# A change to a kernel

A Trainium2 kernel in raw Bass. Each change is traced through the code before it is run; then its result is given, and at the end why.

## The inputs

From the reference program:

~~~python
D_MODEL = 1024
BATCH = 1
SEQ = 1024
DEPTH = 1
A_HEADS = 4
A_HEAD_DIM = 64
A_WIDTH = A_HEADS * A_HEAD_DIM
A_DECAY_LORA = 64
A_ICL_LORA = 64
A_GATE_LORA = 128
A_LN_EPS = 64e-5
B_HEADS = 4
B_HEAD_DIM = 64
B_WIDTH = B_HEADS * B_HEAD_DIM
B_CONV = 4
B_CHUNK = 128
C_Q_HEADS = 8
C_KV_HEADS = 2
C_HEAD_DIM = 64
C_WIDTH = C_Q_HEADS * C_HEAD_DIM
C_KV_WIDTH = C_KV_HEADS * C_HEAD_DIM
WINDOW = 128
C_BLOCK = 128
N_BRANCH = 3
N_GROUPS = 4
EXPERTS_PER_GROUP = 8
N_EXPERTS = N_GROUPS * EXPERTS_PER_GROUP
TOP_K = 2
D_EXPERT = 512
MOE_BLOCK = 128
EPS = 1e-6
ADA_GATE_INIT = 0.5
A_SIZES = (A_WIDTH, A_WIDTH, A_WIDTH, A_DECAY_LORA, A_ICL_LORA, A_GATE_LORA)
A_SHIFT_WIDTH = sum(A_SIZES)
REST_SIZES = (B_WIDTH, B_WIDTH, B_WIDTH, B_WIDTH, B_HEADS, B_HEADS,
              C_WIDTH, C_KV_WIDTH, C_KV_WIDTH, N_BRANCH * D_MODEL)
N_IN = A_SHIFT_WIDTH + sum(REST_SIZES)
kernel_name = 'hybrid_rwkv7_mlstm_swa_hmoe_block'
~~~

The reference program's inputs, by name, type and shape:

~~~text
x: float32 [1, 1024, 1024]
c: float32 [1, 1024]
w_ada: float32 [1, 1024, 6144]
b_ada: float32 [1, 6144]
norm1_g: float32 [1, 1024]
norm2_g: float32 [1, 1024]
w_in: float32 [1, 1024, 5896]
mu_a: float32 [1, 1024]
w0_a: float32 [1, 256]
w2_a: float32 [1, 64, 256]
a0_a: float32 [1, 256]
a2_a: float32 [1, 64, 256]
g2_a: float32 [1, 128, 256]
kk_a: float32 [1, 256]
ka_a: float32 [1, 256]
rk_a: float32 [1, 4, 64]
lnx_g_a: float32 [1, 256]
lnx_b_a: float32 [1, 256]
conv_w_b: float32 [1, 4, 512]
conv_b_b: float32 [1, 512]
bi_b: float32 [1, 4]
bf_b: float32 [1, 4]
hn_g_b: float32 [1, 4, 64]
qn_g_c: float32 [1, 64]
kn_g_c: float32 [1, 64]
sink_c: float32 [1, 8]
w_br_a: float32 [1, 256, 1024]
w_br_b: float32 [1, 256, 1024]
w_br_c: float32 [1, 512, 1024]
w_out: float32 [1, 1024, 1024]
w_rg: float32 [1, 1024, 4]
b_rg: float32 [1, 4]
w_re: float32 [1, 1024, 32]
b_re: float32 [1, 32]
w_e_in: float32 [1, 32, 1024, 1024]
w_e_out: float32 [1, 32, 512, 1024]
~~~

## The kernel

This version passes the check below. Parts that the changes do not touch are left out, as marked.

~~~python
import concourse.bass as bass
from concourse import mybir
from contextlib import ExitStack
T, D = 1024, 1024
P = 128
NT, KT = T // P, D // P
H, N = 4, 64
CH = 8
NG, NE, TOPK, DE = 4, 32, 2, 512
CAP = 96
NX = (T * TOPK - 1) // CAP
NB = NE + NX
# ... lines 13 to 17 left out
def hybrid_block(nc, I, out, dram):
    f32, i32 = mybir.dt.float32, mybir.dt.int32
    ALU, ACT, AX = mybir.AluOpType, mybir.ActivationFunctionType, mybir.AxisListType.X
    ds, ts = bass.ds, bass.ts
    x1_d, xn_d, yslot_d, gates_d, ga_d, mods_d = dram
    ctx = ExitStack()
    with ctx:
        SB = ctx.enter_context(nc.sbuf_tensor("arena", [P, 52992], f32))[:, :]
        PS = [ctx.enter_context(nc.psum_tensor(f"bank{i}", [P, 512], f32))[:, :] for i in range(8)]
        sems = {}
        def sem(name):
            if name not in sems:
                sems[name] = ctx.enter_context(nc.semaphore(name))
            return sems[name]
        def view(off, *dims):
            n = 1
            for d in dims:
                n *= d
            v = SB[:, off:off + n]
            if len(dims) == 2:
                v = v.rearrange("p (a b) -> p a b", a=dims[0])
            if len(dims) == 3:
                v = v.rearrange("p (a b c) -> p a b c", a=dims[0], b=dims[1])
            return v
        G_AX, G_LF, G_Z, G_D, G_MR, G_ARGS, B_CLEARED = range(1, 8)
        G_F, G_ZT, G_ZM, G_MT = range(1, 5)
        F_B, F_A = 2 * NT, 4 * NT
# ... lines 45 to 57 stand in the diff
        ADA_W = [ADA[0], ADA[1], view(24576, 8, 512), RING[1]]
        QK = view(24576, 4, T)
        VO = view(28672, NT, 512)
        XP = [view(28672 + 2048 * i, 2, D) for i in range(4)]
# ... lines 62 to 65 left out
        TMP0 = 39296
        CS = view(TMP0, 2, 9, 129)
        KK = view(TMP0 + 2322, 2, T)
        BA = view(TMP0 + 4370, 2, T)
        TMP1 = TMP0 + 6418
        RAW = [view(TMP1, 1028), view(TMP1 + 1028, 1028)]
        at = [TMP1 + 2056]
        def small(*dims):
            n = 1
            for d in dims:
                n *= d
            v = view(at[0], *dims)
            at[0] += n
            assert at[0] <= 52992, at[0]
            return v
        ident, ones = small(P), small(P)
        msk = small(4, P)
        sU, U = msk[:, 0, :], msk[:, 1, :]
        dist = small(2, 2 * P)
        blk1 = small(P)
        hd2 = small(2)
        id64 = small(N)
        lvl = small(7, P)
        lnxg, lnxb, hng = small(256), small(256), small(256)
        w2a2 = small(256)
        g2s = small(256)
        wr = small(KT, 36)
        br = small(36)
        vecs = small(112)
# ... lines 95 to 99 left out
        w0c, a0c, kkc, kac, rkc = (vcol(2) for _ in range(5))
        cb, cw, cond, qkg = vcol(4), vcol(16), vcol(8), vcol(2)
        cw = cw.rearrange("p (j i) -> p j i", j=4)
        vrow = view(TMP0 + 1024, P)
        sh1, sc1, sh2, sc2 = small(8), small(8), small(8), small(8)
        sh2e, sc2e = small(8), small(8)
        kac1 = small(2)
        bif = small(8)
        sinkr, sinkb = small(8), small(8)
        ss, rstd = small(8), small(8)
# ... lines 110 to 118 stand in the diff
        c_mx, c_nm, c_es, c_sum = (view(TMP0 + 5120 + 8 * i, 8) for i in range(4))
        c_k = view(TMP0 + 5160, 2 * P)
        c_sq = view(TMP0, T)
        c_rs = [view(TMP0 + 1024, 512), view(TMP0 + 1536, 512)]
# ... lines 123 to 130 left out
        g_ax, g_lf, g_F, g_FL, g_Z, g_ZM = (btmp(32) for _ in range(6))
        g_M = btmp(H, 9)
        g_ml, g_dec, g_w, g_mt, g_int, g_emt, g_t = (btmp(32) for _ in range(7))
# ... lines 134 to 146 left out
        assert b0[0] <= TMP0
# ... lines 148 to 157 left out
        def atmp(*dims):
# ... lines 159 to 163 left out
            if 36864 < a0_[0] < TMP0 < a0_[0] + n:
# ... lines 165 to 167 left out
            assert a0_[0] <= TMP0 and (a0_[0] <= 28672 or n + a0_[0] > 28672)
            return v
        a_sm = atmp(H, 4, P)
        a_lo = [atmp(H, N) for _ in range(6)]
# ... lines 172 to 192 left out
        a_bv = acc[:, 256:512].rearrange("p (h n) -> p h n", h=H)
        a_y2 = acc[:, 0:256].rearrange("p (h n) -> p h n", h=H)
        a_sgt = view(TMP1 + 1812, 2)
        k_sq, k_tmp = RAW[0][:, 0:512], RAW[0][:, 512:1024]
        k_rn = [view(2048, 512), view(38680, 512), acc, dist.rearrange("p a n -> p (a n)")]
        b_hh_end, b_ms_end = view(7680, H, N), view(7680 + 256, H)
        GA = [HT[:, c] for c in range(KT)]
# ... lines 200 to 205 left out
        o_hT = view(TMP0 + 1024, KT, P)
        o_sq = view(TMP0, D)
        r_lg = view(TMP0 + 4370, NT, 36)
        r0_ = [TMP0 + 4370 + 288]
# ... lines 210 to 217 left out
        r_gmx, r_gsum, r_l1, r_l2, r_te, r_w1, r_w2 = (rtmp(NT) for _ in range(7))
# ... lines 219 to 224 left out
        r_cnt, r_nx, r_cum, r_ov, r_io = (rtmp(NE) for _ in range(5))
        r_i4, r_iP, r_tok = rtmp(NG), rtmp(P), rtmp(NT)
        r_own, r_over, r_div = (rtmp(NT, TOPK) for _ in range(3))
# ... lines 228 to 239 left out
        e_xs = [view(TMP0 + 2322 + D * s, D) for s in range(2)]
        e_xT = [view(TMP0 + KT * CAP * s, KT, CAP) for s in range(2)]
        e_h, e_hT, e_g = view(36864, 3, P), view(37248, 4, CAP), view(37632, 3, P)
        e_hTl = view(38784, 4, CAP)
        e_y = [view(38016, 768), view(TMP0 + 1536, 768)]
# ... lines 245 to 248 left out
        def bc(ap, n):
            return ap.unsqueeze(2).to_broadcast([ap.shape[0], ap.shape[1], n])
        def mm(o, l, r, start=True, stop=True):
            return nc.tensor.matmul(o, l, r, start=start, stop=stop)
        V, A, G, E = nc.vector, nc.scalar, nc.gpsimd, nc.tensor
        TT, TS, STT = V.tensor_tensor, V.tensor_scalar, V.scalar_tensor_tensor
        w_in = I["w_in"][0].rearrange("(k p) n -> p k n", p=P)
# ... lines 256 to 265 left out
        OFF_QK, OFF_VO, OFF_IF, OFF_QC, OFF_KC, OFF_G = 1024, 1536, 2048, 2056, 2568, 2824
# ... lines 267 to 273 left out
            vec_rows.append((vrow[n:n + src.shape[0], :], src))
            n += src.shape[0]
        for k, name in enumerate(("qn_g_c", "kn_g_c")):
            for a in range(2):
# ... lines 278 to 288 stand in the diff
            return [(w[:, :, :], w_in[:, :, (OFF_QK, OFF_VO)[r - 2]:(OFF_QK, OFF_VO)[r - 2] + 512])]
        slot_count = [0, 16]
        slot_target = []
        for r in range(4):
            slot_count[r % 2] += 16 * len(slot_loads(r))
            slot_target.append(slot_count[r % 2])
        s_slot = [sem("weights_slot0"), sem("weights_slot1")]
        fy_in = [(sem("fy_in0"), 0), (sem("fy_in1"), 0), (sem("xs0_in"), 16 * (NE // 2)), (sem("xs1_in"), 16 * (NE // 2))]
        m_in = [(sem("wide_in0"), 80), (sem("wide_in1"), 80), (s_slot[0], slot_target[2]), (s_slot[1], slot_target[3])]
        smalls = [
            (bif[:, 0:4], I["bi_b"].to_broadcast([P, 4])), (bif[:, 4:8], I["bf_b"].to_broadcast([P, 4])),
            (lnxg, I["lnx_g_a"].to_broadcast([P, 256])), (lnxb, I["lnx_b_a"].to_broadcast([P, 256])),
            (hng, I["hn_g_b"].rearrange("a h n -> a (h n)").to_broadcast([P, 256])),
# ... lines 302 to 304 left out
            (br[:, 0:4], I["b_rg"].to_broadcast([P, 4])), (br[:, 4:36], I["b_re"].to_broadcast([P, 32])),
            (sinkr, I["sink_c"].to_broadcast([P, CH])),
# ... lines 307 to 309 left out
        def _(sp):
            for i in range(4):
                sp.dma_start(XP[i], x_t[2 * i:2 * i + 2].rearrange("t p n -> p t n")).then_inc(sem(f"rows_in{i}"), 16)
            sp.wait_ge(sem("vecs_in"), 16 * len(vec_rows))
            def ada(i):
# ... lines 315 to 333 stand in the diff
            weights(1)
            for i in range(4, 8):
                ada(i)
            weights(2)
            ada(8)
            ada(9)
            weights(3)
            ada(10)
            ada(11)
            def columns(dst, o, c):
                sp.dma_start(dst, w_in[:, :, ds(o + P * c, P)]).then_inc(sem("fill_w"), 16)
            def fill_columns(f):
                sp.dma_start(FWS[f % 2], w_in[:, :, ds((0, OFF_G)[f // NT] + P * (f % NT), P)]).then_inc(s_fill[f % 2], 16)
# ... lines 347 to 360 left out
            sp.dma_start(FW, w_in[:, :, ds(OFF_G + 2 * D, P)]).then_inc(sem("small_in"), 16)
# ... lines 362 to 367 left out
            def weights_b(c):
                sp.dma_start(FWB, w_in[:, :, ds(OFF_G + D + P * c, P)]).then_inc(sem("fill_wb"), 16)
# ... lines 370 to 387 left out
            sp.wait_ge(sem("row_out"), 16 * 4)
            sp.dma_start(gt1, gates_d[0:1, :].to_broadcast([P, D])).then_inc(sem("gate_in"), 16)
            sp.dma_start(gtb, I["b_ada"][:, 2 * D:3 * D].to_broadcast([P, D])).then_inc(sem("gate_in"), 16)
            for dst, src in ((gt2, gates_d[1:2, :]), (gt2b, I["b_ada"][:, 5 * D:6 * D])):
                sp.dma_start(dst[0:CAP, :], src[:, 0:768].to_broadcast([CAP, 768])).then_inc(sem("gate_in"), 16)
                for t in range(3):
                    sp.dma_start(dst[CAP:P, ts(t, 256)], src[:, 768:D].to_broadcast([QT, 256])).then_inc(sem("gate_in"), 16)
# ... lines 395 to 400 left out
            for t in range(NT):
# ... lines 402 to 408 left out
                if t >= 2:
                    sp.wait_ge(sem(f"rows_st{t % 2}"), 16 * (t // 2))
                    sp.wait_ge(sem("x_norm"), NT + t - 1)
                    sp.wait_ge(sem("x_used"), NT + t - 1)
# ... lines 413 to 431 left out
            sp.wait_ge(sem("x_used"), 2 * NT)
# ... lines 433 to 476 left out
        def _(pool):
            chain = [0]
            def link(ins):
                chain[0] += 1
# ... lines 481 to 486 stand in the diff
            link(G.memset(msk, 1.0))
            for k, op in ((0, ALU.is_gt), (1, ALU.is_ge)):
                link(G.affine_select(out=msk[:, k, :], in_=msk[:, k, :], compare_op=op, fill=0.0, base=0,
                                pattern=[[1, P]], channel_multiplier=-1))
# ... lines 491 to 516 left out
            link(G.memset(dist[:, 0, 0:P], BIG))
            link(G.memset(KC[:, 0:P], 0.0))
            link(G.memset(VC[:, 0, :, 0:64], 0.0))
            link(G.memset(VC[:, :, :, 64:65], 1.0))
            link(G.memset(RAW[0][:, 0:3], 0.0))
# ... lines 522 to 527 stand in the diff
                    .then_inc(sem("slots_zero"), 16)
            pool.wait_ge(sem("c_normed"), 5)
            def staged(c):
                if c:
# ... lines 532 to 548 left out
            for c in range(NT):
                pool.wait_ge(sem("b_exp"), c + 1)
                G.tensor_tensor(b_e, b_e, U.unsqueeze(1).to_broadcast([P, H, P]), ALU.mult).then_inc(sem("b_masked"), 1)
# ... lines 552 to 564 left out
            def tmix(c, first=False):
# ... lines 566 to 572 left out
                for q in range(6):
                    for b in halves:
                        G.tensor_tensor(a_lo[q][b], a_sm[b, :, 0, b], lvl[b, q, b].unsqueeze(1).to_broadcast([N, H, N]),
# ... lines 576 to 589 left out
            for n in range(16):
                c = n % KT
                pool.wait_ge(sem("m_prod"), 4 * NT + n + 1)
                if n < KT:
# ... lines 594 to 600 left out
            G.iota(r_io, pattern=[[-1, NE]], base=NE, channel_multiplier=0, allow_small_or_imprecise_dtypes=True)\
                .then_inc(sem("setup_pool"), 1)
            pool.wait_ge(sem("setup_pool"), R_IOTA)
            G.iota(r_iP, pattern=[[1, P]], base=0, channel_multiplier=0, allow_small_or_imprecise_dtypes=True)\
                .then_inc(sem("setup_pool"), 1)
# ... lines 606 to 655 left out
                                            in_offset=bass.IndirectOffsetOnAxis(ap=ix[:, t:t + 1], axis=0))\
                        .then_inc(fy_in[t % 4][0], 16)
        @block.tensor
        def _(pe):
# ... lines 660 to 679 stand in the diff
                    if i > 4:
                        pe.wait_ge(sem("row"), (5, 10, 11).index(i) + 1)
                    ins = mm(PS[7][:, :], ones, acc)
                ins.then_inc(sem("ada_sum"), 1)
            def x_transposes(t):
# ... lines 685 to 688 left out
                for k in range(KT):
                    ins = E.transpose(PS[2 * (t % 2) + k // 4][:, ts(k % 4, P)], XB[t][:, ts(k, P)], ident)
                ins.then_inc(sem("x_used"), 1)
            for t in range(4):
# ... lines 693 to 705 stand in the diff
            def modulated(half, k):
                if k in K_ACT:
                    pe.wait_ge(sem("xT_a"), NT + len(K_ACT) * half + K_ACT.index(k) + 1)
                else:
                    pe.wait_ge(sem("xT_v"), 4 + len(K_DVE) * half + K_DVE.index(k) + 1)
            g = [0]
            def group(width, operands, ready=None):
# ... lines 713 to 715 left out
                for k in range(KT):
                    if ready is not None:
                        modulated(ready, k)
                    l, r = operands(k)
                    ins = mm(b[:, 0:width], l, r, k == 0, k == KT - 1)
                ins.then_inc(sem("proj"), 1)
# ... lines 722 to 730 stand in the diff
                        after(i)
            def c_norm(i):
                for half in range(2):
                    pe.wait_ge(sem("c_sq"), 2 * i + half + 1)
# ... lines 735 to 737 left out
            def after_q(i):
                if i:
                    c_norm(i - 1)
                if i >= 2:
                    ada(i + 2)
            by_channel(0, 4, after_q)
            pe.wait_ge(s_slot[1], slot_target[1])
            w1 = RING[1]
# ... lines 746 to 748 left out
            ada(6)
# ... lines 750 to 753 left out
            by_channel(2, 4, lambda i: ada(7 + i))
            pe.wait_ge(s_slot[1], slot_target[3])
            def gates(n):
                pe.wait_ge(sem("gates_dve"), (G_LF, G_Z, G_D, G_MR)[n])
                if n == 0:
                    mm(PS[6][:, 0:32], U, g_lf)
                    ins = mm(PS[6][:, 32:64], ones, g_lf)
                if n == 1:
                    ins = E.transpose(PS[7][0:32, 0:P], g_Z, ident)
                if n == 2:
                    ins = mm(PS[6][:, 64:96], ones[0:32, :], g_D[0:32, :])
# ... lines 765 to 767 left out
            for t in range(NT):
                group(512, lambda k: (HT[:, k, ts(t, P)], RING[1][:, k, :]))
                if t == 2:
                    ada(11)
# ... lines 772 to 833 left out
            def front(c):
# ... lines 835 to 841 left out
                mm(PS[0], ones[0:32, :], b_bd[0:32]).then_inc(sem("b_mu"), 1)
# ... lines 843 to 848 left out
            def lora(q):
                p, hs = q // 2, ts(q % 2, 512)
                if q == 0:
                    pe.wait_ge(sem("setup_act"), A_TANH)
# ... lines 853 to 1048 left out
            for k in range(KT):
                ins = mm(PS[2][:, 0:36], ones, r_lg[:, k, :], k == 0, k == KT - 1)
# ... lines 1051 to 1053 left out
            for n in range(16):
                if n >= 4:
                    pe.wait_ge(sem("m_prod"), 4 * NT + n - 3)
                for k in range(2):
                    ins = mm(PS[4 + n % 4], WA[:, k, ts(n % KT, P)], YT[k][:, ts(n // KT, 512)], k == 0, k == 1)
                ins.then_inc(sem("m_pair"), 1)
            pe.wait_ge(sem("merge_w"), 48)
            def transposes(t):
# ... lines 1062 to 1065 left out
                for k in range(KT):
                    ins = E.transpose(PS[4 + k // 4][:, ts(k % 4, P)], o_x[t % 2][:, ts(k, P)], ident)
                ins.then_inc(sem("x_used"), 1)
            def logits(t):
# ... lines 1070 to 1073 left out
                for k in range(KT):
                    ins = mm(PS[6][:, 0:36], o_hT[:, k, :], wr[:, k, :], k == 0, k == KT - 1)
                ins.then_inc(sem("r_mm"), 1)
            def ranks(t):
# ... lines 1078 to 1084 left out
                mm(o, ones, r_pre[:, t], False, True).then_inc(sem("r_rank"), 1)
# ... lines 1086 to 1090 left out
            def w_out_half(t, j, k0, k1):
                if t >= 2 and k0 == 0:
                    pe.wait_ge(sem("o_out"), 2 * (t - 2) + j + 1)
                for k in range(k0, k1):
                    ins = mm(PS[2 * (t % 2) + j], MP[t][:, ts(k, P)], WO[j][:, k, :], k == 0, k == KT - 1)
                if k1 == KT:
                    ins.then_inc(sem("o_mm"), 1)
            for t in range(NT):
# ... lines 1099 to 1102 left out
                w_out_half(t, 0, 0, KT)
# ... lines 1104 to 1108 left out
                w_out_half(t, 1, 2, KT)
# ... lines 1110 to 1117 left out
            mm(PS[5][:, 0:NE], ones, r_mem[:, (NT - 1) % 2], True, False)
            mm(PS[5][:, 0:NE], ones, r_pre[:, NT - 1], False, True).then_inc(sem("r_rank"), 1)
            table(NT - 1)
            pe.wait_ge(sem("router_dve"), COUNTS)
            def xT(e, s):
                for k in range(KT):
# ... lines 1124 to 1212 left out
        def _(act):
            chain = [0]
            def link(ins):
                chain[0] += 1
                ins.then_inc(sem("act_step"), 1)
                act.wait_ge(sem("act_step"), chain[0])
# ... lines 1219 to 1223 left out
            def x_out(t):
                act.wait_ge(sem("x_used"), t + 1)
                for j in range(1 if t < 4 else 2):
                    ins = A.activation(HT[:, 4 * j:4 * j + 4, ts(t, P)], PS[2 * (t % 2) + j].rearrange("p (k n) -> p k n", k=4), ACT.Copy)
                ins.then_inc(sem("xT_a"), 1)
            for t in range(4):
# ... lines 1230 to 1245 stand in the diff
                for k in K_ACT:
                    h = HT[:, k, ts(half, 512)]
                    A.activation(h, h, ACT.Identity, scale=sc1[:, k:k + 1], bias=sh1[:, k:k + 1]).then_inc(sem("xT_a"), 1)
            act.wait_ge(sem("setup_pool"), CONSTS)
# ... lines 1250 to 1263 left out
            def c_tile(dst, i):
                for half in range(2):
                    b = bank()
                    done(A.activation(dst[:, ts(half, 512)], b, ACT.Copy))
                if i:
                    c_root(i - 1)
                for half in range(2):
# ... lines 1271 to 1276 stand in the diff
                A.activation(rowb[0:1, :], PS[7][0:1, :], ACT.Copy).then_inc(sem("row"), 1)
                act.wait_ge(sem("row"), n + 1)
                act.dma_start(gates_d[n // 2:n // 2 + 1, ts(n % 2, 512)], rowb[0:1, :]).then_inc(sem("row_out"), 16)
            for i in range(4):
# ... lines 1281 to 1284 left out
            for t in range(NT):
                b = bank()
                A.activation(VC[:, t + 1, :, 0:64], b[:, 0:128].rearrange("p (a n) -> p a n", a=2), ACT.Copy)
                done(A.activation(gif[:, t, :], b[:, 128:136], ACT.Copy))
                if t == 0:
                    c_root(4)
            for i in range(4):
                if i >= 2:
                    act.wait_ge(sem("b_conv"), i - 1)
                for half in range(2):
                    b = bank()
                    done(A.activation(RAW[i % 2][:, ds(3 + 512 * half, 512)], b, ACT.Copy))
            row(2)
            def silu_qk(i):
                act.wait_ge(sem("b_conv"), i + 1)
                A.activation(QK[:, i], QK[:, i], ACT.Silu).then_inc(sem("b_silu"), 1)
            silu_qk(0)
            silu_qk(1)
            for t in range(NT):
                b = bank()
                A.activation(VO[:, t, 256:512], b[:, 256:512], ACT.Sigmoid)
                done(A.activation(VO[:, t, 0:256], b[:, 0:256], ACT.Copy))
                if t < 2:
                    silu_qk(2 + t)
                if t == 3:
                    row(3)
                    act.wait_ge(sem("row_out"), 64)
# ... lines 1312 to 1325 left out
            def filled(c, half):
# ... lines 1327 to 1329 left out
                A.activation(RAW[0][:, ds(3 + 512 * half, 512)], (PS[1], PS[7])[half], ACT.Copy).then_inc(sem("pa_out"), 1)
            def attn(c):
                act.wait_ge(sem("c_pT"), 4 * c + 2)
                A.activation(c_pT[:, 0:4, :], PS[2], ACT.Copy)
                A.activation(c_pT[:, 4:8, :], PS[3], ACT.Copy).then_inc(sem("c_pT_out_a"), 1)
# ... lines 1335 to 1338 left out
                A.activation(QC[:, :, ts(c, P)], PS[6].rearrange("p (i n) -> p i n", i=4), ACT.Copy).then_inc(sem("mix_done"), 1)
                if c < NT - 1:
                    filled(c + 1, 0)
            def keys(c):
                if c:
                    act.wait_ge(sem("b_scores"), c)
                A.activation(b_k, QK[:, 2:4, ts(c, P)], ACT.Copy, scale=N ** -0.5).then_inc(sem("b_k"), 1)
# ... lines 1346 to 1352 left out
            A.activation(PA[0:64, 6], PA[0:64, 6], ACT.Tanh).then_inc(sem("setup_act"), 1)
# ... lines 1354 to 1356 left out
            def mlstm_out(c):
                act.wait_ge(sem("mix_yT"), NT + c + 1)
                A.activation(QK[:, 0:2, ts(c, P)], PS[7][:, 256:512].rearrange("p (a n) -> p a n", a=2), ACT.Copy)\
                    .then_inc(sem("mix_done"), 1)
            def decays(c):
# ... lines 1362 to 1368 left out
                A.activation(a_sg, PA[:, 7, ts(c, P)], ACT.Copy).then_inc(sem("a_sg"), 1)
            for c in range(NT):
# ... lines 1371 to 1373 left out
                A.activation(b_kt, PS[3][:, 0:256], ACT.Copy).then_inc(sem("b_kt"), 1)
# ... lines 1375 to 1383 left out
                if c == 1:
                    act.wait_ge(sem("a_shift"), 8)
                    A.activation(PA[:, 7], PA[:, 7], ACT.Sigmoid).then_inc(sem("setup_act"), 1)
# ... lines 1387 to 1394 left out
                A.activation(ga_o[:, 0:512], PS[5], ACT.Copy).then_inc(sem("ga_out"), 1)
                if c < NT - 1:
                    keys(c + 1)
                else:
                    act.wait_ge(sem("setup_act"), A_GSIG)
# ... lines 1400 to 1407 left out
                A.activation(ga_o[:, 512:1024], PS[6], ACT.Copy).then_inc(sem("ga_out"), 1)
# ... lines 1409 to 1416 left out
            def y_out(c):
                act.wait_ge(sem("mix_yT"), 2 * NT + c + 1)
                A.activation(PA[:, 0:2, ts(c, P)], PS[0][:, 0:256].rearrange("p (a n) -> p a n", a=2), ACT.Copy)\
                    .then_inc(sem("mix_done"), 1)
            def tmix(c, first=False):
                act.wait_ge(sem("a_tr"), c + 1)
                A.activation(a_AZ[:, :, 0:N], PS[0][:, 0:256].rearrange("p (h n) -> p h n", h=H), ACT.Copy)
                A.activation(a_tok[:, 0, :], PS[0][:, 256:512], ACT.Copy)
                A.activation(a_tok[:, 1:3, :], PS[1].rearrange("p (a n) -> p a n", a=2), ACT.Copy).then_inc(sem("a_tok"), 1)
# ... lines 1426 to 1430 left out
                for q in range(1, 7):
                    act.wait_ge(sem("a_A1"), 6 * c + q)
                    if q < 6:
                        A.activation(a_A1[:, 0:2], PS[2][:, 0:128].rearrange("p (h n) -> p h n", h=2), ACT.Copy)
                        ins = A.activation(a_A1[:, 2:4], PS[5][:, 128:256].rearrange("p (h n) -> p h n", h=2), ACT.Copy)
                    else:
                        ins = A.activation(a_A1[halves[1]], PS[2][halves[1], 0:256].rearrange("p (h n) -> p h n", h=H), ACT.Copy)
# ... lines 1438 to 1441 left out
                A.activation(a_AZ[:, :, N:P], PS[5][:, 0:256].rearrange("p (h n) -> p h n", h=H), ACT.Copy).then_inc(sem("a_Zs"), 1)
                gate(c, 2, first)
                act.wait_ge(sem("a_WU"), c + 1)
                A.activation(a_WU, PS[2].rearrange("p (h n) -> p h n", h=H), ACT.Copy).then_inc(sem("a_WUs"), 1)
                act.wait_ge(sem("a_gb"), c + 1)
                A.activation(a_gt, PS[1][:, 256:512], ACT.Copy).then_inc(sem("a_sg"), 1)
# ... lines 1448 to 1454 left out
            for n in range(16):
                c, hs = n % KT, ts(n // KT, 512)
                act.wait_ge(m_in[c // 2][0], m_in[c // 2][1] + 16)
                A.activation(GA[c][:, hs], GA[c][:, hs], ACT.Sigmoid).then_inc(sem("m_sg"), 1)
            for t in range(NT):
# ... lines 1460 to 1468 left out
                act.wait_ge(sem("x_used"), NT + t + 1)
                A.activation(o_hT[:, 0:4, :], PS[4].rearrange("p (k n) -> p k n", k=4), ACT.Copy).then_inc(sem("xT_a"), 1)
# ... lines 1471 to 1476 left out
            def xT_out(e, s, ks=KT):
# ... lines 1478 to 1482 left out
            def modulate(e, s):
                act.wait_ge(sem("xs_used"), e + 1)
                for k in range(KT):
                    ins = A.activation(e_xT[s][:, k, :], e_xT[s][:, k, :], ACT.Identity, scale=sc2e[:, k:k + 1], bias=sh2e[:, k:k + 1])
                ins.then_inc(sem("e_xT"), 1)
            def silu(e, first=False):
# ... lines 1489 to 1491 left out
                for r in range(3):
                    ins = A.activation(e_g[:, r, :], E_GU[r][:, 0:P], ACT.Silu)
# ... lines 1494 to 1552 left out
        def _(dve):
            chain = [0]
            dsem = sem("dve_step")
            def link(ins):
                chain[0] += 1
                ins.then_inc(dsem, 1)
                dve.wait_ge(dsem, chain[0])
# ... lines 1560 to 1570 left out
            dve.wait_ge(sem("vecs_T"), 1)
            V.tensor_copy(vecs[:, 0:NV], PS[7][:, 0:NV]).then_inc(sem("setup_dve"), 1)
            dve.wait_ge(sem("setup_dve"), VECS)
            link(TS(qkg[:, 0:1], qkg[:, 0:1], N ** -0.5, None, ALU.mult))
            link(TS(kac1, kac, -1.0, 1.0, ALU.mult, ALU.add))
            def norms(n):
                dve.wait_ge(sem("x_ss"), n + 1)
                link(V.reciprocal(rstd[:, 4 * n:4 * n + 4], ss[:, 4 * n:4 * n + 4]))
                for t in range(4 * n, 4 * n + 4):
                    TS(XB[t], XB[t], rstd[:, t:t + 1], None, ALU.mult).then_inc(sem("x_norm"), 1)
            def x_out(t):
                dve.wait_ge(sem("x_used"), t + 1)
# ... lines 1583 to 1599 stand in the diff
            norms(0)
# ... lines 1601 to 1614 stand in the diff
            dve.wait_ge(sem("xT_v"), 4)
            for half in range(2):
                for k in K_DVE:
                    h = HT[:, k, ts(half, 512)]
                    TS(h, h, sc1[:, k:k + 1], sh1[:, k:k + 1], ALU.mult, ALU.add).then_inc(sem("xT_v"), 1)
            def c_norm(i):
                dst = QC[:, i] if i < 4 else KC[:, P:]
                g = qkg[:, 0:1] if i < 4 else qkg[:, 1:2]
                for half in range(2):
                    dve.wait_ge(sem("c_rs"), 2 * i + half + 1)
                    link(V.reciprocal(c_rs[half], c_rs[half]))
                    ins = STT(dst[:, ts(half, 512)], dst[:, ts(half, 512)], g, c_rs[half], ALU.mult, ALU.mult)
# ... lines 1627 to 1629 left out
            for i in range(4):
                c_norm(i)
                ada(4 + i)
            c_norm(4)
            ada(8)
            for i in range(4):
                dve.wait_ge(sem("proj_out"), 18 + 2 * i + 2)
                link(TS(QK[:, i], RAW[i % 2][:, 3:3 + T], cw[:, 3, i:i + 1], cb[:, i:i + 1], ALU.mult, ALU.add))
                for j in (2, 1, 0):
                    ins = STT(QK[:, i], RAW[i % 2][:, j:j + T], cw[:, j, i:i + 1], QK[:, i], ALU.mult, ALU.add)
# ... lines 1640 to 1642 left out
                if i < 3:
                    ada(9 + i)
            dve.wait_ge(sem("ada_sum"), 12)
# ... lines 1646 to 1649 left out
            link(TT(gif, gif, bif.unsqueeze(1).to_broadcast([P, NT, 8]), ALU.add))
            STT(g48(g_ax), gif[:, :, 4:8], -1.0, gif[:, :, 4:8], ALU.mult, ALU.max).then_inc(sem("gates_dve"), 1)
            dve.wait_ge(sem("gates_act"), G_LN)
            STT(g48(g_lf), gif[:, :, 4:8], 0.0, g48(g_t), ALU.min, ALU.subtract).then_inc(sem("gates_dve"), 1)
# ... lines 1654 to 1661 left out
            TS(g_D[0:32, :], ident[0:32, 0:32], g_cm[0:32, 127:128], None, ALU.mult).then_inc(sem("gates_dve"), 1)
# ... lines 1663 to 1675 left out
            TS(g_mr[0:32, :], g_cm[0:32, :], g_mc[0:32, 0:1], None, ALU.max).then_inc(sem("gates_dve"), 1)
# ... lines 1677 to 1683 left out
            def weighted(c):
                dve.wait_ge(sem("mix_staged"), NT + c + 1 if c else 1)
                TT(b_wv, b_v, bc(g_w[:, ts(c, 4)], 65), ALU.mult).then_inc(sem("b_wv"), 1)
                TT(b_bd[0:32], g_mr[0:32, :].unsqueeze(1).to_broadcast([32, H, P]), bc(ident[0:32, ts(c, 4)], P), ALU.mult)\
                    .then_inc(sem("b_bd"), 1)
            weighted(0)
            def attn_scored(c):
                dve.wait_ge(sem("c_scores"), c + 1)
                for i in range(4):
                    for a in range(2):
                        slope = 2.0 ** -(4 * a + i + 1)
                        ins = STT(c_sc[:, 2 * i + a, :], dist[:, 1 if c else 0, :], -slope,
# ... lines 1696 to 1699 left out
                TS(c_nm, c_mx, -1.0, None, ALU.mult)
# ... lines 1701 to 1708 left out
            def attn(c):
# ... lines 1710 to 1715 left out
                link(TT(PA[:, c], RAW[0][:, 2:2 + T], RAW[0][:, 3:3 + T], ALU.subtract))
                STT(PA[:, c], PA[:, c], mu[:, c:c + 1], RAW[0][:, 3:3 + T], ALU.mult, ALU.add).then_inc(sem("a_shift"), 1)
# ... lines 1718 to 1724 left out
            def middles(c):
                mid = CS[:, :, ds(c, 1), 64].rearrange("p a o -> p (a o)")
                TS(a_pb, mid, -KAPPA, None, ALU.mult)
                TS(a_nb, mid, KAPPA, None, ALU.mult)
                link(TT(a_sgt, CS[:, :, ds(c, 1), 128].rearrange("p a o -> p (a o)"), mid, ALU.subtract))
                TT(a_sgt, a_sgt, CS[:, :, ds(c + 1, 1), 64].rearrange("p a o -> p (a o)"), ALU.add).then_inc(sem("a_nb"), 1)
            def bonus_keys(c):
                for p in range(2):
                    ins = STT(a_rk[:, p, :], PA[:, p, ts(c, P)], rkc[:, p:p + 1], PA[:, 2 + p, ts(c, P)], ALU.mult, ALU.mult)
                ins.then_inc(sem("a_rk"), 1)
            def operands(c):
                cs = ts(c, P)
                dve.wait_ge(sem("a_e"), c + 1)
                STT(a_ar[:, :, 0, :], KK[:, :, cs], -1.0, a_e[:, :, 0:128], ALU.mult, ALU.mult)
# ... lines 1739 to 1741 left out
            def keyed(q):
# ... lines 1743 to 1745 left out
                for t in range(4 * h, 4 * h + 4):
                    ins = V.tensor_tensor_scan(out=CS[:, p, t, 1:129], data0=ones, data1=KK[:, p, ts(t, P)], initial=0.0,
                                               op0=ALU.mult, op1=ALU.add)
                link(ins)
                TS(KK[:, p, hs], PA[:, 2 + p, hs], kkc[:, p:p + 1], None, ALU.mult).then_inc(sem("a_kk"), 1)
                link(TS(k_tmp, BA[:, p, hs], kac[:, p:p + 1], kac1[:, p:p + 1], ALU.mult, ALU.add))
# ... lines 1752 to 1759 left out
            def mlstm(c):
# ... lines 1761 to 1763 left out
                for h in range(H):
                    ins = TS(b_e[:, h, :], PS[0][:, ts(h, P)], g_Z[:, ds(4 * c + h, 1)], 0.0, ALU.subtract, ALU.max)
# ... lines 1766 to 1784 left out
                for h in range(H):
                    a, p = h % 2, h // 2
                    rows = slice(64 * a, 64 * a + 64)
                    ins = STT(b_st[rows, p, :], b_st[rows, p, :], g_dec[rows, ds(4 * c + h, 1)], PS[7][rows, ds(65 * p, 65)],
# ... lines 1789 to 1800 left out
                lk(STT(b_d, b_h[:, :, 64], -1.0, b_h[:, :, 64], ALU.mult, ALU.max))
# ... lines 1802 to 1806 left out
                TS(b_ms, b_ms, 1.0 / N, EPS, ALU.mult, ALU.add).then_inc(sem("root_asked"), 1)
# ... lines 1808 to 1814 left out
                if 1 <= c <= 4:
                    dve.wait_ge(sem("a_ss"), c)
                    TS(k_rn[c - 1], PS[4], 1e-24, None, ALU.max).then_inc(sem("a_kkn"), 1)
# ... lines 1818 to 1831 left out
            def tmix(c, first=False):
# ... lines 1833 to 1836 left out
                idb = id64.unsqueeze(1).to_broadcast([P, H, N])
# ... lines 1838 to 1881 left out
                TT(a_qs, PS[4][:, 0:128].rearrange("p (a n) -> p a n", a=2), id64.unsqueeze(1).to_broadcast([P, 2, N]), ALU.add)
                for p in range(2):
                    ins = TS(a_gs[:, p, :], PS[5][:, ds(256 + 64 * p, N)], a_g[c % 2][:, p:p + 1], None, ALU.mult)
# ... lines 1885 to 1892 left out
                for h in range(H):
                    a, p = h % 2, h // 2
                    rows = slice(64 * a, 64 * a + 64)
                    ins = STT(a_st[rows, p, :], PS[3 + a][rows, ts(2 + p, N)], a_g[c % 2][rows, p:p + 1], a_gs[rows, p, :], ALU.mult, ALU.add)
# ... lines 1897 to 1905 left out
                lk(TS(a_m4, a_m4, -1.0 / N, None, ALU.mult))
# ... lines 1907 to 1909 left out
                root_by_act(TS(a_t4, a_t4, 1.0 / N, A_EPS, ALU.mult, ALU.add), ROOT_A + 1 + c)
# ... lines 1911 to 1923 left out
            for n in range(16):
                dve.wait_ge(sem("m_pair"), n + 1)
                dve.wait_ge(sem("m_sg"), 4 * NT + n + 1)
                ga = GA[n % KT][:, ts(n // KT, 512)]
# ... lines 1928 to 1934 left out
            def router(t):
                dve.wait_ge(sem("x_used"), NT + t + 1)
# ... lines 1937 to 1940 left out
                STT(r_lg[:, t, :], PS[6][:, 0:36], rstd[:, t:t + 1], br, ALU.mult, ALU.add).then_inc(sem("r_lg"), 1)
            def route(t):
# ... lines 1943 to 1945 left out
                link(STT(r_gx, lg, r_gmx[:, t:t + 1], r_i4, ALU.is_ge, ALU.mult))
                link(V.tensor_reduce(out=r_gv, in_=r_gx, axis=AX, op=ALU.max))
                link(TS(r_gm, r_i4, r_gv, -BIG, ALU.not_equal, ALU.mult))
# ... lines 1949 to 1974 left out
            dve.wait_ge(sem("setup_pool"), R_IOTAP)
# ... lines 1976 to 2001 left out
            TS(i_tab[:, 0:NE], PS[7][:, 0:NE], float(T), None, ALU.add).then_inc(sem("router_dve"), 1)
# ... lines 2003 to 2042 left out
            def blocks_table():
                TS(r_own, r_own, float(-NE), None, ALU.add).then_inc(sem("x_step"), 1)
                dve.wait_ge(sem("x_step"), 1)
                for a, (hot, into) in enumerate(((x_hot, x_in), (x_hot2, x_in2))):
                    TT(hot, r_iP.unsqueeze(1).to_broadcast([P, NT, P]), bc(r_rank[:, :, a], P), ALU.is_equal)
                    TT(into, r_iP[:, 0:NX].unsqueeze(1).to_broadcast([P, NT, NX]), bc(r_own[:, :, a], NX), ALU.is_equal)                        .then_inc(sem("x_step"), 1)
# ... lines 2049 to 2052 left out
                TS(i_tab[:, NE:NBP], PS[7][:, 0:NBP - NE], float(T), None, ALU.add).then_inc(sem("router_dve"), 1)
# ... lines 2054 to 2140 left out
            for t in range(NT):
# ... lines 2142 to 2144 left out
                STT(f_x[t], y1, w2[:, t:t + 1], f_x[t], ALU.mult, ALU.add).then_inc(sem("f_sum"), 1)
def kernel(**inputs):
# ... lines 2147 to 2150 left out
    arrays, I = {}, {}
    for name, a in inputs.items():
        a = np.ascontiguousarray(a)
        arrays[f"in_{name}"] = a
        I[name] = nc.dram_tensor(f"in_{name}", a.shape, mybir.dt.from_np(a.dtype), kind="ExternalInput").ap()
# ... lines 2156 to 2164 left out
~~~

## The check

Each version is built for the chip and then run in the instruction-level simulator with its race detector on. The run must end, and the outputs must be finite and agree with the reference within bounds. A version can fail by a data race, a semaphore race, a deadlock, NaN or inf, wrong values, a read of memory that it has not written, or a refusal by the build. The simulator fills memory that was never written with NaN and refuses most reads of bytes that still belong to an earlier tile.

## Change 1, to the kernel above

~~~diff
--- before.py
+++ after.py
@@ -45,13 +45,14 @@
         G_LN, G_DONE = range(1, 3)
         VECS, MOD1, WR_SHIFT, WR_SCALE, WR_BIAS = range(1, 6)
         TABLE, COUNTS, EXTRAS, X_TABLE = range(NT + 1, NT + 5)
-        IDENT, CONSTS, R_IOTA, R_IOTAP = range(1, 5)
-        COND, ADA_ROW0, ADA_ROW2, A_TANH, A_GSIG = range(1, 6)
+        IDENT, CONSTS, Q_TILE, _, _, _, R_IOTA, R_IOTAP = range(1, 9)
+        COND, ADA_ROW, _, _, _, A_TANH, A_GSIG = range(1, 8)
         K_ACT, K_DVE = (1, 4, 7), (0, 2, 3, 5, 6)
         HT_A, HT_V = NT + 2 * len(K_ACT), 4 + 2 * len(K_DVE)
         ROOT_A = NT
         Q_ROOTS = {3: 0, 5: 1}
         RING = [view(0, 8, 512), view(4096, 8, 512)]
+        QW = view(28672, 8, 512)
         HT = view(8192, KT, T)
         PA = view(16384, 8, T)
         ADA = [view(16384, 8, 512), view(20480, 8, 512)]
@@ -110,9 +111,10 @@
         gif = small(NT, 8)
         eps24 = small(1)
         rowb = VO[:, 6]
-        ada_r = [view(TMP0 + 5416, 512), view(TMP0 + 4096, 512)]
         acc = small(512)
-        acc3 = RAW[1][:, 512:1024]
+        ada_r = [view(TMP0 + 5416, 512), view(TMP0 + 4096, 512), acc, RAW[1][:, 512:1024]]
+        condb = view(TMP0 + 2400, 8, 32)
+        sel = small(1)
         c_sc = view(TMP0, 8, 2 * P)
         c_pT = view(TMP0 + 2048, 16, P)
         c_q = view(TMP0 + 4096, 4, P)
@@ -278,11 +280,9 @@
                 vec_rows.append((vrow[n + k:n + k + 1, N * a:N * a + N], I[name]))
         NV = n + 2
         def slot_loads(r):
-            w = RING[r % 2]
+            w = RING[r % 2] if r else QW
             if r == 0:
-                return [(w[:, :, P * i + N * a:P * i + N * a + N],
-                         w_in[:, :, OFF_QC + 256 * a + N * i:OFF_QC + 256 * a + N * i + N])
-                        for i in range(4) for a in range(2)]
+                return [(w[:, :, :], w_in[:, :, OFF_QC:OFF_QC + 512])]
             if r == 1:
                 return [(w[:, :, 0:256], w_in[:, :, OFF_KC:OFF_KC + 256]),
                         (w[:, :, 256:264], w_in[:, :, OFF_IF:OFF_IF + 8])]
@@ -315,19 +315,20 @@
                 if i == 4:
                     sp.wait_ge(sem("ada_sum"), 1)
                 if i >= 5:
-                    sp.wait_ge(sem("ada_acc"), 1 if i == 5 else i - 3)
+                    sp.wait_ge(sem("ada_acc" if i > 5 else "ada_sum"), i - 5 if i > 5 else 2)
                 dst = ADA_W[i] if i < 4 else ADA[i % 2]
                 loaded = s_slot[1] if i == 3 else sem("wide_in2") if i == 2 else sem(f"wide_in{i % 2}")
                 sp.dma_start(dst, w_ada[:, :, 512 * i:512 * i + 512]).then_inc(loaded, 16)
             def weights(r):
                 if r == 1:
-                    sp.wait_ge(sem("ada_acc"), 2)
+                    sp.wait_ge(sem("ada_sum"), 4)
                 if r >= 2:
                     sp.wait_ge(sem("proj"), (8, 18)[r - 2])
                 for dst, src in slot_loads(r):
                     sp.dma_start(dst, src).then_inc(s_slot[r % 2], 16)
             for i in range(4):
                 ada(i)
+            sp.wait_ge(sem("x_used"), 4)
             weights(0)
             for dst, src in smalls:
                 sp.dma_start(dst, src).then_inc(sem("small_in"), 16)
@@ -481,6 +482,9 @@
                 ins.then_inc(sem("pool_step"), 1)
                 pool.wait_ge(sem("pool_step"), chain[0])
             link(G.memset(ones, 1.0))
+            link(G.memset(sel, 0.0))
+            for c in range(4):
+                link(G.memset(sel[32 * c:32 * c + 1, :], 1.0))
             link(G.memset(ident, 0.0))
             G.affine_select(out=ident, in_=ident, compare_op=ALU.not_equal, fill=1.0, base=0,
                             pattern=[[-1, P]], channel_multiplier=1).then_inc(sem("setup_pool"), 1)
@@ -522,6 +526,11 @@
             link(G.memset(RAW[1][:, 0:3], 0.0))
             link(G.iota(i_tok, pattern=[[P, NT]], base=0, channel_multiplier=1))
             G.memset(eps24, 1e-24).then_inc(sem("setup_pool"), 1)
+            pool.wait_ge(s_slot[0], slot_target[0])
+            for i in range(4):
+                G.tensor_copy(RING[0][:, :, ts(i, P)].rearrange("p k (a n) -> p k a n", a=2),
+                              QW.rearrange("p k (a i n) -> p k a i n", a=2, i=4)[:, :, :, i])\
+                    .then_inc(sem("setup_pool"), 1)
             pool.wait_ge(sem("proj"), 8)
             for b in range(NE, NB):
                 pool.dma_start(ys_b[b].rearrange("p (a n) -> p a n", a=8), KC[0:CAP, 0:P].unsqueeze(1).to_broadcast([CAP, 8, P]))\
@@ -660,20 +669,26 @@
             pe.wait_ge(sem("setup_pool"), IDENT)
             pe.wait_ge(sem("vecs_in"), 16 * len(vec_rows))
             E.transpose(PS[7][:, 0:NV], vrow[0:NV, :], ident[0:NV, 0:NV]).then_inc(sem("vecs_T"), 1)
+            R_BANK = (PS[7], PS[5], PS[4], PS[7])
             def ada_row(i):
-                pe.wait_ge(sem(f"wide_in{i}"), 16)
-                for k in range(KT):
-                    ins = mm(PS[7 - i][0:1, :], cond[:, k:k + 1], ADA_W[i][:, k, :], k == 0, k == KT - 1)
+                pe.wait_ge(s_slot[1] if i == 3 else sem(f"wide_in{i}"), 16)
+                if i == 3:
+                    pe.wait_ge(sem("setup_act"), ADA_ROW)
+                for u in range(2):
+                    for c in range(4):
+                        ins = mm(R_BANK[i][32 * c:32 * c + 32, :], condb[:, 4 * u + c, :], ADA_W[i][:, 4 * u + c, :], u == 0, u == 1)
                 ins.then_inc(sem("ada_sum"), 1)
             def ada_columns(i):
-                pe.wait_ge(sem("setup_act"), ADA_ROW2 if i else ADA_ROW0)
+                pe.wait_ge(sem("setup_act"), ADA_ROW + i)
                 for q in range(4):
-                    mm(PS[6][:, 4 * i + q:4 * i + q + 1], ada_r[i // 2][0:1, ts(q, P)], ones[0:1, 0:1])
+                    ins = mm(PS[6][:, 4 * i + q:4 * i + q + 1], ada_r[i][:, ts(q, P)], sel)
+                if i == 3:
+                    ins.then_inc(sem("vecs_T"), 1)
             def ada(i):
-                pe.wait_ge(sem("ada_acc"), i // 2 + 1 if i < 4 else i - 1)
+                pe.wait_ge(sem("ada_acc"), i - 3)
                 if i % 6 < 4:
                     for q in range(4):
-                        ins = mm(PS[6][:, 4 * i + q:4 * i + q + 1], (acc3 if i == 3 else acc)[:, ts(q, P)], ones[:, 0:1])
+                        ins = mm(PS[6][:, 4 * i + q:4 * i + q + 1], acc[:, ts(q, P)], ones[:, 0:1])
                 else:
                     if i == 4:
                         pe.wait_ge(sem("setup_dve"), VECS)
@@ -693,13 +708,14 @@
                 x_transposes(t)
             pe.wait_ge(sem("setup_act"), COND)
             ada_row(0)
-            ada_row(2)
+            ada_row(1)
             for t in range(4, NT):
                 x_transposes(t)
-            ada_columns(0)
-            ada_columns(2)
-            ada(1)
-            ada(3)
+            for i in range(3):
+                ada_columns(i)
+                if i < 2:
+                    ada_row(i + 2)
+            ada_columns(3)
             pe.wait_ge(sem("setup_pool"), CONSTS)
             pe.wait_ge(sem("xT_a"), NT)
             pe.wait_ge(sem("xT_v"), 4)
@@ -722,9 +738,12 @@
                 g[0] += 1
                 return ins
             def by_channel(r, n_tiles, after=None):
-                pe.wait_ge(s_slot[r % 2], slot_target[r])
+                if r:
+                    pe.wait_ge(s_slot[r % 2], slot_target[r])
                 w = RING[r % 2]
                 for i in range(n_tiles):
+                    if r == 0:
+                        pe.wait_ge(sem("setup_pool"), Q_TILE + i)
                     for half in range(2):
                         group(512, lambda k: (w[:, k, ts(i, P)], HT[:, k, ts(half, 512)]), half if r == i == 0 else None)
                     if after:
@@ -1230,16 +1249,21 @@
                 squares(t)
             A.activation(ss[:, 0:4], ss[:, 0:4], ACT.Sqrt, scale=1.0 / D, bias=EPS).then_inc(sem("x_ss"), 1)
             act.wait_ge(sem("setup_dve"), VECS)
-            A.activation(cond, cond, ACT.Silu).then_inc(sem("setup_act"), 1)
+            link(A.activation(cond, cond, ACT.Silu))
+            A.activation(condb, cond.unsqueeze(2).to_broadcast([P, 8, 32]), ACT.Copy).then_inc(sem("setup_act"), 1)
             for t in range(4):
                 squares(t + 4)
                 x_out(t)
             A.activation(ss[:, 4:8], ss[:, 4:8], ACT.Sqrt, scale=1.0 / D, bias=EPS).then_inc(sem("x_ss"), 1)
+            def row_out(n):
+                act.wait_ge(sem("ada_sum"), n + 1)
+                A.activation(ada_r[n], (PS[7], PS[5], PS[4], PS[7])[n], ACT.Copy).then_inc(sem("setup_act"), 1)
             for n in range(2):
-                act.wait_ge(sem("ada_sum"), n + 1)
-                A.activation(ada_r[n][0:1, :], PS[7 - 2 * n][0:1, :], ACT.Copy).then_inc(sem("setup_act"), 1)
+                row_out(n)
             for t in range(4, NT):
                 x_out(t)
+            for n in range(2, 4):
+                row_out(n)
             act.wait_ge(sem("xT_a"), NT)
             act.wait_ge(sem("setup_dve"), MOD1)
             for half in range(2):
@@ -1271,6 +1295,8 @@
                     act.wait_ge(sem("proj_out"), g[0] - 1 + half)
                     A.activation(c_sq[:, ts(half, 512)], dst[:, ts(half, 512)], ACT.Square).then_inc(sem("c_sq"), 1)
             def row(n):
+                if n == 0:
+                    act.wait_ge(sem("setup_pool"), Q_TILE + 3)
                 act.wait_ge(sem("ada_sum"), (5, 6, 11, 12)[n])
                 if n:
                     act.wait_ge(sem("row_out"), 16 * n)
@@ -1583,17 +1609,12 @@
                 V.tensor_copy(HT[:, 4:8, ts(t, P)], PS[2 * (t % 2) + 1].rearrange("p (k n) -> p k n", k=4))\
                     .then_inc(sem("xT_v"), 1)
             def ada(i):
-                if i == 3:
-                    dve.wait_ge(s_slot[1], 16)
-                else:
-                    dve.wait_ge(sem(f"wide_in{i % 2}"), 16 * (i // 2 if i > 3 else 1))
-                if i > 3:
-                    dve.wait_ge(sem("ada_sum"), i)
-                w = RING[1] if i == 3 else ADA[i % 2]
-                to = acc3 if i == 3 else acc
-                link(TS(to, w[:, 0, :], cond[:, 0:1], None, ALU.mult))
+                dve.wait_ge(sem(f"wide_in{i % 2}"), 16 * (i // 2))
+                dve.wait_ge(sem("ada_sum"), i)
+                w = ADA[i % 2]
+                link(TS(acc, w[:, 0, :], cond[:, 0:1], None, ALU.mult))
                 for k in range(1, KT):
-                    ins = STT(to, w[:, k, :], cond[:, k:k + 1], to, ALU.mult, ALU.add)
+                    ins = STT(acc, w[:, k, :], cond[:, k:k + 1], acc, ALU.mult, ALU.add)
                     if k < KT - 1:
                         link(ins)
                 ins.then_inc(sem("ada_acc"), 1)
@@ -1601,14 +1622,12 @@
             for t in range(4):
                 x_out(t)
             dve.wait_ge(sem("setup_act"), COND)
-            ada(1)
             norms(1)
-            ada(3)
             def modulation(i0, sh, sc, gamma):
                 link(TT(sh, PS[6][:, 4 * i0:4 * i0 + 8], badac[:, 4 * i0:4 * i0 + 8], ALU.add))
                 link(TT(sc, PS[6][:, 4 * i0 + 8:4 * i0 + 16], badac[:, 4 * i0 + 8:4 * i0 + 16], ALU.add))
                 return STT(sc, sc, 1.0, gamma, ALU.add, ALU.mult)
-            dve.wait_ge(sem("ada_sum"), 4)
+            dve.wait_ge(sem("vecs_T"), 2)
             modulation(0, sh1, sc1, n1g).then_inc(sem("setup_dve"), 1)
             dve.wait_ge(sem("setup_dve"), MOD1)
             dve.wait_ge(sem("xT_a"), NT)
~~~

### Trace

1. Hunks in order.
   - Constants: `setup_pool` gains `Q_TILE` and three more values, `setup_act` gains two; `QW` is placed at word 28672.
   - Buffers: `ada_r` has four entries, including `acc` and half of `RAW[1]`; `condb` and `sel` are new.
   - `slot_loads(0)` is one load into `QW`.
   - SP: new thresholds for `ada_acc` and `ada_sum`, and a wait on `x_used` 4.
   - Pool: `sel` memsets, and four copies from `QW` to `RING[0]`.
   - PE: four `ada_row` calls into banks 7, 5, 4, 7 by quadrant; four `ada_columns`; a second `vecs_T` increment; `by_channel(0)` waits on `setup_pool`.
   - ACT: `condb`, `row_out` 0..3, a wait in `row(0)`.
   - DVE: `ada(1)` and `ada(3)` removed; modulation waits on `vecs_T` 2.

2. Constants. `range(1, 9)` fills eight names: IDENT 1, CONSTS 2, Q_TILE 3, R_IOTA 7, R_IOTAP 8. Pool increments are the ident select 1, `eps24` 2, copies 3 to 6, then the iotas 7 and 8. `range(1, 8)` fills seven: COND 1, ADA_ROW 2, A_TANH 6, A_GSIG 7. ACT increments are `condb` 1, `row_out` 2 to 5, Tanh 6, Sigmoid 7. Both agree.

3. Does loading `QW` overwrite live rows? `QW` covers 28672 to 32768, which is `XP[0]` and `XP[1]`, four row tiles. SP waits `x_used` 4, raised by the fourth transposition. Those tiles pass through squares, `x_ss`, `norms(0)` and the transposes. The definition of `XB` and the first wait inside `x_transposes` are left out, but `rows_in0..3` and the two-tile shape fit that mapping. On that reading the last reader has finished.

4. Can SP stall in a cycle at that wait? All four `ada` loads precede it. Transposes 0 to 3 need `rows_in`, `vecs_in` and constants, not `weights(0)`. No printed dependence returns to the smalls.

5. Column order of the copies. The old load put `OFF_QC + 256*a + 64*i + n` at `128*i + 64*a + n`. The new source view `(a i n)` with a=2, i=4 gives 256a+64i+n, and the destination `(a n)` inside `ts(i, P)` gives 128i+64a+n. For i=0, a=1 both put source 256 at column 64; for i=3, a=1 both put 448 at 448. The copies are SBUF to SBUF with three free dimensions, legal for Pool, and partition-local, so each Q7 core reads its own partitions.

6. Does anything write `QW` before the copies finish? `rowb = VO[:, 6]` is 31744 to 32256, inside `QW`. `row(0)` waits for `Q_TILE + 3` = 6, the last copy. Later `VO` writes follow on ACT behind that wait. PE tile i waits 3+i, so `RING[0]` is filled before it is read; `weights(2)` waits `proj` 8, and those eight groups include all four tiles. This closes both buffers.

7. Slot counts: target 0 is 16, target 1 is 16+32=48, target 2 is 32, target 3 is 64. `m_in` takes its numbers from the same list. Slot 0 goes beyond 16 only after `proj` 8, which needs the copies, so Pool's wait at 16 has one meaning. Other users of `s_slot` are left out.

8. `ada_row` arithmetic. For c=0, chunks 0 and 4 accumulate in partitions 0..31; for c=3, chunks 3 and 7 in 96..127. `start` at u=0 clears its own quadrant only: the Trainium skill's PSUM page gives the zero region as bank by quadrants written, so four open groups in one bank do not disturb each other. It also lets different column tiles share a bank. Output starts 0, 32, 64, 96 are the tile starts the TensorE page lists. `condb[:, j, :]` is `cond[:, j]` repeated 32 times, so each quadrant holds a finite partial row.

9. `ada_columns` multiplies all 128 rows of `ada_r[i]` by `sel`, which is one at rows 0, 32, 64 and 96. The sum is chunks 0 to 7 once each. Could an unwritten row bring NaN through 0×NaN? ACT copies all 128 partitions of the bank, and all four quadrants were written. The `sel` memsets are linked before the IDENT increment, and PE waits for it.

10. Bank reuse. PS[7] first holds the vector transpose; COND follows ACT's wait on VECS, so DVE has read it. `ada_row(3)` waits ADA_ROW, which is `row_out(0)` completed. `ada(4)` writes PS[7] after `ada_columns(3)` waited `setup_act` 5. Banks 5 and 4 are evacuated by values 3 and 4, awaited before the groups. PS[6] is read by DVE after `vecs_T` 2; transposes stay in banks 0 to 3.

11. Is `vecs_T` ambiguous? Increment 1 is the vector transpose, increment 2 the last column matmul, both PE in order. The TensorE page states that matmuls complete in program order, so value 2 covers columns 0 to 3.

12. Order trip. PE: row 0, row 1, transposes 4..7, column 0 (needs 2), row 2, column 1 (needs 3), row 3, column 2 (needs 4), column 3 (needs 5). ACT: `row_out` 0 and 1 after `ada_sum` 1 and 2, `x_out` 4..7, then `row_out` 2 and 3 after `ada_sum` 3 and 4. DVE `norms(1)` needs COND and `x_ss`, neither of which needs later PE work. There is no cycle.

13. Removal of DVE `ada(1)` and `ada(3)` takes waits with it. The remaining `acc` hazard: DVE `ada(4)` overwrites `acc`, read by `ada_columns(2)`, while its own `ada_sum` 4 only covers row 3. The earlier DVE wait on `vecs_T` 2 covers that read. `RAW[1]`'s upper half is rewritten by ACT only after projections issued behind column 3.

14. Loads. SP `ada(4)` reuses `ADA[0]` after `ada_sum` 1 and `ada(5)` reuses `ADA[1]` after 2. `ada(6)` waits `ada_acc` 1 and `ada(11)` waits 6, the increment of `ada(9)`. PE `ada(4)` waits 1 and `ada(11)` waits 8. DVE expects `wide_in0` 32 at i=4 and `wide_in1` 32 at i=5. `weights(1)` overwrites `RING[1]` after `ada_sum` 4, when row 3 has read it. The total of 80 in `m_in` still holds.

15. Space for `condb`: it is 39296+2400 to +2656, clear of `vrow` (+1024 to +1152), `c_sq`, `c_rs` and both TMP0 `ada_r` rows. `KK` and `c_pT` use it later, behind PE work. The scratch outputs of `squares` and of Pool's constants are in left-out lines; no printed line puts them there. `sel` adds one word.

16. Weighing. No printed line yields a fault. The riskiest new access is the DMA into `QW` over the x rows and under `rowb`; `sp.wait_ge(sem("x_used"), 4)` and the wait on `Q_TILE + 3` close it. Residual doubt lies in hidden scratch overlapping `condb` and in the builder's handling of column tile 96. The forecast is a pass.

Verdict before the run: it passes the check (chance of passing: 80 in 100).

### Result

The version passed the check. It also gave the right result on a Trainium2 chip.

## Why change 1 passed

A near version failed with a data race:

~~~text
RaceCondition: Single-core race (core 0)
WRITE(arena) without proper synchronization with prior op READ(arena) which is Pool instruction #64, but this WRITE is only synchronized with Pool instructions through #63.
Prior Instruction I-536 :  PL TensorCopy out=[dt.float32@arena_set+384:[[52992, 128], [512, 8], [1, 128]]] in=[dt.float32@arena_set+28864:[[52992, 128], [256, 16], [1, 64]]]  update:S[setup_pool]++1
Current Instruction I-6112 : ACT Activation wait:S[ada_sum]>=5 out=[dt.float32@arena_set+31744:[[52992, 1], [1, 512]]] in=[dt.float32@bank7_set:[[512, 1], [1, 512]], 0, 1, 0] func=ActivationFunctionType.Copy  update:S[row]++1
~~~

From that version to this one:

~~~diff
--- before.py
+++ after.py
@@ -1296,4 +1296,6 @@
                     A.activation(c_sq[:, ts(half, 512)], dst[:, ts(half, 512)], ACT.Square).then_inc(sem("c_sq"), 1)
             def row(n):
+                if n == 0:
+                    act.wait_ge(sem("setup_pool"), Q_TILE + 3)
                 act.wait_ge(sem("ada_sum"), (5, 6, 11, 12)[n])
                 if n:
~~~

The change puts the four query-weight tiles through `QW`, words 28672 to 32768, and Pool copies them out while PE and ACT run on. `rowb = VO[:, 6]` is words 31744 to 32256, inside `QW`.

The easiest place to break is the first `row(0)` write. The fourth copy reads from 28864 in sixteen runs of 64, step 256; the runs at 31936 and 32192 lie in `rowb`, on partition 0 too.

`ada_sum` 5 does not cover that copy. It comes from PE `ada(4)`, called in `after_q(2)`, after tile 2's wait for `Q_TILE + 2` = 5, the third copy. The near version's message says exactly this: ACT writes 31744 after `ada_sum` 5, synchronized with Pool through #63, while #64 is the prior read.

The differing line, `act.wait_ge(sem("setup_pool"), Q_TILE + 3)`, waits for 6, the fourth copy's increment. Its rule is in the Trainium skill's overview page: engines have their own streams and are ordered only by semaphores. The later `VO` writes follow on ACT. The load into `QW` is held by `sp.wait_ge(sem("x_used"), 4)`.

The trace in hindsight. Step 6 decided it: it found `rowb` at 31744 to 32256 inside `QW` and closed it with "`row(0)` waits for `Q_TILE + 3` = 6, the last copy", the very line that the near version lacks.



Step 3 rested on the left-out definition of `XB` and the first wait in `x_transposes`; step 15 on left-out scratch of `squares`. The pass settles both for this program in the checker. The build and the right result on the chip settle step 16's doubt about column tile 96. Step 6 did not say why `ada_sum` 5 is too weak: it reaches only the third copy.

To carry over. When a new staging buffer is laid over memory that another engine later writes, find that engine's first write and check that its wait covers the last copy out of the buffer, since a wait passed on through a third engine may cover only the copies that engine had needed so far.
